# A change to a kernel

A Trainium2 kernel in raw Bass. Each change is traced through the code before it is run; then its result is given, and at the end why.

## The inputs

From the reference program:

~~~python
D_MODEL = 1024
BATCH = 1
SEQ = 256
DEPTH = 2
GRID_W = 64
N_HEADS = 16
HEAD_DIM = D_MODEL // N_HEADS
MAX_WIN_ROWS = 8
WIN_COLS = 16
COL_QBLOCK = 16
COL_BAND = COL_QBLOCK + WIN_COLS
NEG_INF = -1e30
CONV_WIDTH = 3
PEER_HEADS = 8
PEER_N_KEYS = 128
PEER_N_EXPERTS = PEER_N_KEYS * PEER_N_KEYS
PEER_TOPK = 16
PEER_KEY_DIM = 256
PEER_HALF_DIM = PEER_KEY_DIM // 2
PEER_TOK_CHUNK = 128
N_MIXERS = 2
RMS_EPS = 1e-6
HEAD_DIM_2 = 64
ROPE_THETA = 10000.0
NORM_EPS = 1e-6
Q_BLOCK = 128
NEG_INF_2 = -1e30
FORCE_SELECT = 1e9
NSA_HEADS = 8
NSA_KV_GROUPS = 2
NSA_HEADS_PER_GROUP = NSA_HEADS // NSA_KV_GROUPS
NSA_CMP_LEN = 32
NSA_CMP_STRIDE = 16
NSA_SEL_LEN = 64
NSA_SEL_TOPK = 16
NSA_WINDOW = 512
NSA_BRANCHES = 3
MOBA_HEADS = 8
MOBA_BLOCK = 256
MOBA_TOPK = 3
MEM_LEN = 256
MEM_HEADS = 4
RET_HEADS = 4
RET_QK_DIM = D_MODEL // RET_HEADS
RET_V_DIM = 2 * D_MODEL // RET_HEADS
RET_CHUNK = 128
NSA_Q_W = NSA_HEADS * HEAD_DIM_2
NSA_KV_W = NSA_KV_GROUPS * HEAD_DIM_2
def setup_inputs(seed=0):
    out = dict(first_inputs(seed))
    for name, value in second_inputs(seed + 1).items():
        if name != "x":
            out[name + "_2"] = value
    return out
def setup_inputs(seed=0):
    import zlib
    import numpy as np
    out = dict(_drawn_inputs(seed))
    spreads = {}
    factors = {'norm_ffn': 4.047,
     'l0_norm_g_2': 8.0,
     'l0_nsa_gate_b_2': 8.0,
     'l0_cmp_pe_k_2': 8.0,
     'l0_cmp_pe_v_2': 3.538,
     'l1_norm_g_2': 2.773,
     'l1_w_mem_kv_2': 3.07,
     'mem_norm_g_2': 8.0,
     'final_norm_g_2': 2.791}
    for name, (base, spread) in spreads.items():
        noise = np.random.default_rng([zlib.crc32(name.encode()), seed]).standard_normal(out[name].shape)
        drawn = base * np.exp(spread * noise) if base else spread * noise
        out[name] = jnp.asarray(drawn.astype(out[name].dtype))
    for name, factor in factors.items():
        out[name] = (out[name] * factor).astype(out[name].dtype)
    return out
~~~

## The kernel

This version passes the check below. Parts that the changes do not touch are left out, as marked.

~~~python
import math
from contextlib import ExitStack
import numpy as np
import concourse.bass as bass
from concourse import mybir
F32 = mybir.dt.float32
F32R = mybir.dt.float32r
BF16 = mybir.dt.bfloat16
U32 = mybir.dt.uint32
I32 = mybir.dt.int32
ALU = mybir.AluOpType
ACT = mybir.ActivationFunctionType
AX = mybir.AxisListType.X
P = 128
SEQ, D = 256, 1024
TT = SEQ // P
KT = D // P
# ... lines 18 to 22 left out
NA_HEADS, HEAD = 16, 64
PEER_HEADS, N_KEYS, TOPK = 8, 128, 16
# ... lines 25 to 65 left out
assert O_YT + ODD_OUT // P * SEQ <= O_T + 2 * SEQ and O_YT_LOW + ODD_OUT // P * SEQ <= E_TMP
UNIT = 1024
UKT = 2
RAW, SPLIT = 4, 2
# ... lines 70 to 73 left out
FIRST, SLOTS = 72, 54
EXP_TILES, SUM_TILES, CHOICE_TILES = (26, 54), (30, 59), (34, 62)
# ... lines 76 to 83 left out
def tiles_before(q):
    return FIRST + q * SLOTS // QUADS + 1
# ... lines 86 to 90 left out
        self.at = {}
# ... lines 92 to 94 left out
    def add(self, name, count=1, own=True, ring="all"):
# ... lines 96 to 167 left out
      for a in range(NA_HEADS) if at[a] == n]
def na_steps(n):
    return [k for k, (kind, a) in enumerate(NA) if {"S": NA_S, "T": NA_T, "O": NA_O}[kind][a] == n]
EVEN_T_TILES = (8, 7, 9, 0, 1, 10, 2, 3, 4, 5, 6)
EVEN_ROPED = (0, 2, 4, 6, 6, 8, 10, 10, 12, 12, 0)
for _n in range(37):
    if even_heads_at(_n):
        EVEN_PLAN.setdefault((_n // 4, _n % 4), []).insert(0, ("ev", _n))
for _s in range(MEM_HEADS + LAG["O"]):
    ODD_PLAN.setdefault((5 + (_s + 1) // 4, (_s + 1) % 4), []).append(("om", _s))
def build(nc, d, out):
    ctx = ExitStack()
    with ctx:
        def sb(name, shape, dt=F32):
            return ctx.enter_context(nc.sbuf_tensor(name, shape, dt))
        sems = {}
        def sem(name):
            if name not in sems:
                sems[name] = ctx.enter_context(nc.semaphore(name))
            return sems[name]
        place_at = [(nc.sbuf_base + 63) // 64 * 64]
        def place(name, shape, dt=F32, at=None):
            size = math.prod(shape[1:]) * (2 if dt == BF16 else 4)
            if at is None:
                at = place_at[0]
                place_at[0] += (size + 63) // 64 * 64
            place_of[name] = at
            return nc.alloc_sbuf_tensor_at(name, list(shape), dt, offset=at)
        place_of = {}
        resid = place("resid", [P, TT, D])
        xh, xl = place("xh", [P, KT, SEQ], F32R), place("xl", [P, KT, SEQ], F32R)
        raw = place("raw", [P, RAW, UNIT])
        wh, wl = place("wh", [P, SPLIT, UNIT], F32R), place("wl", [P, SPLIT, UNIT], F32R)
        arena = place("arena", [P, ARENA])
        aux = place("aux", [P, 7456])
        ident = place("ident", [P, P])
        gains = place("gains", [P, len(NORMS), KT])
        small = place("small", [P, 64])
        convw = place("convw", [P, KT, 3])
        pos_i = place("pos_i", [P, TT], I32)
        gate_b = place("gate_b", [P, 24])
        pe_k = place("pe_k", [P, CMP_LEN])
        pe_v = place("pe_v", [P, CMP_LEN])
        w2k = place("w2k", [P, 2, HEAD])
        w2v = place("w2v", [P, HEAD])
        ret_stats = place("ret_stats", [P, RET_HEADS * TT, 2])
        bn = place("bn", [P, TT, 6])
        assert place_at[0] <= nc.sbuf_usable_end, (place_at[0], nc.sbuf_usable_end)
        def parts(name, words, tiles):
            size = tiles * SEQ
            return [place(f"{name}_{p}", [P, tiles, SEQ], F32R, place_of["arena"] + 4 * (words + k * size))
                    for k, p in enumerate("hl")]
        x_raw = parts("x_raw", 0, KT)
        na_out = parts("na_out", L_OT, KT)
        conv_out = parts("conv_out", C_YT, KT)
        mem_in_T = parts("mem_in", E_T, KT)
        ev_out = parts("ev_out", E_YT, EVEN_OUT // P)
# ... lines 225 to 230 stand in the diff
        weight_high = place("weight_high", [P, SEQ], F32, at)
        at += 4 * SEQ
        key_pairs = place("key_pairs", [P, SEQ, 2, 2], BF16, at)
        at += 2 * 4 * SEQ
        rest_pairs = place("rest_pairs", [P, 2, SEQ, 2], BF16, at)
        at += 2 * 4 * SEQ
        onehot = place("onehot", [P, RING, QUAD, 2, N_KEYS], BF16, at)
        at += 2 * RING * QUAD * 2 * N_KEYS
# ... lines 239 to 244 stand in the diff
        banks = [ctx.enter_context(nc.psum_tensor(f"bank{b}", [P, 512], F32)) for b in range(8)]
        def view(off, *shape):
            n = math.prod(shape)
            names = "abcd"[:len(shape)]
            v = arena[:, off:off + n]
            if len(shape) == 1:
                return v
            return v.rearrange(f"p ({' '.join(names)}) -> p {' '.join(names)}",
                               **{c: s for c, s in zip(names[1:], shape[1:])})
        def aux_view(off, *shape):
            n = math.prod(shape)
            names = "abcd"[:len(shape)]
            v = aux[:, off:off + n]
            if len(shape) == 1:
                return v
            return v.rearrange(f"p ({' '.join(names)}) -> p {' '.join(names)}",
                               **{c: s for c, s in zip(names[1:], shape[1:])})
        J = Jobs()
        units = []
        first_unit, chunk_end = {}, {}
        def weight(name, w, cols, order=None, chunks=None, rows=None):
            first_unit[name], chunk_end[name] = len(units), []
            for c0, n in chunks or [(c * CHUNK, min(CHUNK, cols - c * CHUNK)) for c in order or range(-(-cols // CHUNK))]:
                for k0 in (g * UKT * P for g in rows or range(w.shape[0] // (UKT * P))):
                    units.append((w[k0:k0 + UKT * P, c0:c0 + n].rearrange("(k p) n -> p k n", p=P), UKT, n))
                chunk_end[name].append(len(units))
        def weight_in(name, w, order):
# ... lines 272 to 326 left out
        def add_jobs(name, chunks, plan):
            for c in range(chunks + 1):
                if c < chunks:
                    J.add(name, 2, own=False, ring="projection")
                for u in range(KT // UKT):
# ... lines 332 to 359 left out
        def bank(j):
            return banks[J.bank[j]]
        filled = [sem(f"bank{b}_filled") for b in range(8)]
        read = [sem(f"bank{b}_read") for b in range(8)]
        def wait_filled(eng, j):
            if j in unit_of:
                eng.wait_ge(units_used, unit_of[j])
# ... lines 367 to 370 left out
        counts = {}
        def count(name):
            counts[name] = counts.get(name, 0) + 1
            return counts[name]
        const_loaded = sem("const_loaded")
        N_CONST = 11
        norm_loaded = sem("identity_and_gains_loaded")
        x_loaded = [sem(f"x{t}_loaded") for t in range(TT)]
        half_done = sem("down_first_half_done")
        landed = [sem(f"raw{s}_landed") for s in range(RAW)]
        hi_ready, lo_ready = sem("unit_high_ready"), sem("unit_low_ready")
        units_used = sem("units_used")
        x_whole, x_high, x_low = sem("x_whole"), sem("x_high"), sem("x_low")
        extra_loaded = {n: sem(f"{n}_loaded") for n in ("bias0", "bias1", "bias2", "bias3", "keys", "cmpw", "decay", "gain", "mem", "masks", "lanes")}
        residual_ready = sem("residual_ready")
        RES = {n: i + 1 for i, n in enumerate(("wo", "peer0", "conv", "peer1", "between", "even", "odd"))}
        dve_step, act_step = sem("dve_step"), sem("act_step")
        squared, scale_ready = sem("norm_squared"), sem("norm_scale_ready")
        exponent = sem("exponent_set")
        summed, row_scale = sem("norm_summed"), sem("norm_row_scale")
        ret_shifted = sem("ret_variance_shifted")
        ret_var, ret_scale = sem("ret_variance"), sem("ret_scale")
        scores_shifted, weights_ready = sem("scores_shifted"), sem("weights_ready")
        top_ready, top_exp = sem("top_ready"), sem("top_exp")
        top_split = sem("choices_split")
        onehots, first_weighted = sem("onehots_ready"), sem("first_keys_weighted")
        rests_weighted = sem("first_keys_weighted_by_rests")
# ... lines 398 to 403 stand in the diff
        cmp_ready, cmp_exp_in, cmp_exp = sem("cmp_ready"), sem("cmp_exp_in"), sem("cmp_exp")
        tables = sem("rope_tables")
        stored_out = sem("output_stored")
        nsa_gate = sem("nsa_gate")
        silu_done = sem("silu_done")
        ret_ready = sem("ret_scores_ready")
        conv_ready = sem("conv_ready")
        final_ready, final_scaled, final_gained = sem("final_ready"), sem("final_scaled"), sem("final_gained")
        gate_in = sem("gate_in")
        first_bank = sem("last_unit_first_bank")
        angle_ready = sem("angle_ready")
        def unit_wait(base, i):
            return i * 4 + base
        def split_groups():
            order, n = {}, 0
            for name, count_ in (("norm_attn", 4), ("na_oT", 4), ("norm_peer0", 4), ("rescaled0", 4), ("norm_conv", 4), ("conv", 4),
                                 ("norm_peer1", 4), ("rescaled1", 4), ("norm_mem", 4), ("norm_even", 4), ("even_yT", 5),
                                 ("norm_odd", 4), ("odd_yT", 9)):
                order[name] = n
                n += count_
            return order
        XG = split_groups()
        s_buf = aux_view(0, 3, TT, SEQ)
        pT_buf = aux_view(1536, 2, 2 * TT, P)
        na_s, na_pT = aux_view(0, 6, TT, SEQ), aux_view(3072, 6, 2 * TT, P)
        ev_s, ev_pT = aux_view(0, 4, TT, SEQ), aux_view(5408, 4, 2 * TT, P)
        def scores_of(name, n):
# ... lines 431 to 449 left out
        acts = view(0, N_KEYS, SEQ)
# ... lines 451 to 478 left out
        na_q, na_k = view(L_QT, KT, SEQ), view(L_KT, KT, SEQ)
# ... lines 480 to 534 left out
        def _(sp):
            for t in range(TT):
                sp.dma_start(resid[:, t, :], d["x"][t * P:(t + 1) * P, :]).then_inc(x_loaded[t], 16)
            def load(n):
                src, kts, cols = units[n]
                if n >= RAW:
                    sp.wait_ge(lo_ready, n - RAW + 1)
                dst = raw[:, n % RAW, 0:kts * cols].rearrange("p (k n) -> p k n", k=kts)
                sp.dma_start(dst, src).then_inc(landed[n % RAW], 16)
            n = 0
            while n < len(units):
# ... lines 546 to 550 left out
                for name in ("w_upT", "w_down"):
                    with sp.Fori(0, N_KEYS // RAW) as i:
                        for k in range(RAW):
                            sp.wait_ge(lo_ready, unit_wait(n + k - RAW + 1, i))
                            src = d[name][bass.ds(i * RAW + (layer * N_KEYS + k), 1)]
# ... lines 556 to 566 left out
        def _(pool):
            def const(dst, src):
                pool.dma_start(dst, src).then_inc(const_loaded, 16)
# ... lines 570 to 586 left out
                    summed_up(pool.tensor_scalar(small[:, 4:6], small[:, 4:6], math.sqrt(D), None, ALU.mult))
                    pool.tensor_tensor(token, small[:, 4:6], small[:, 62:64], ALU.mult).then_inc(row_scale, 1)
                else:
                    pool.tensor_scalar(token, small[:, 4:6], math.sqrt(D), None, ALU.mult).then_inc(row_scale, 1)
            pool.memset(small[:, 58:60], -0.5).then_inc(exponent, 1)
            pool.wait_ge(exponent, 1)
            row_scales("attn")
            const(convw[:], d["conv_w"])
            const(pos_i[:], d["positions"])
            const(gate_b[:], d["gate_b"].partition_broadcast(P))
            const(pe_k[:], d["pe_k"])
            const(pe_v[:], d["pe_v"])
            for dup in range(2):
                const(w2k[dup * HEAD:(dup + 1) * HEAD, 0, :], d["w2_k"])
                const(w2k[dup * HEAD:(dup + 1) * HEAD, 1, :], d["w2_k"])
            const(w2v[0:HEAD, :], d["w2_v"])
            const(w2v[HEAD:P, :], d["w2_v"])
            for g in range(4):
                pool.wait_ge(units_used, 1 + 5 * g)
                pool.dma_start(na_bias[:, 4 * g:4 * g + 4], d["na_bias"][:, 4 * g:4 * g + 4])\
                    .then_inc(extra_loaded[f"bias{g}"], 16)
            def dump(name):
                if DEBUG:
                    pool.wait_ge(residual_ready, 4 * RES[name])
                    pool.dma_start(d["dbg"][RES[name] - 1], resid[:]).then_inc(sem("dbg"), 16)
            for layer, done in enumerate(("wo", "conv")):
                row_scales(f"peer{layer}")
                pool.dma_start(view(P_KEYS, HP, N_KEYS), d["keysT"][layer])\
# ... lines 615 to 620 stand in the diff
                    pool.dma_start(gain_bc, d["norm_final"].partition_broadcast(P)).then_inc(extra_loaded["gain"], 16)
                    pool.dma_start(inv_freq, d["c_inv_freq"].partition_broadcast(P)).then_inc(extra_loaded["masks"], 16)
                    pool.dma_start(causal, d["c_causal"]).then_inc(extra_loaded["masks"], 16)
                    pool.dma_start(cmp_mask, d["c_cmp_mask"]).then_inc(extra_loaded["masks"], 16)
                    pool.wait_ge(units_used, first_unit["down1"] + HALF)
                    for t in range(TT):
                        pool.dma_start(view(0, TT, D)[:, t, :], d["mem"][t * P:(t + 1) * P, :])\
                            .then_inc(extra_loaded["mem"], 16)
                    row_scales("mem")
                row_scales(("conv", "between")[layer])
                dump(("peer0", "peer1")[layer])
            row_scales("even")
            for kv in "kv":
                pool.dma_start(w1[kv], d[f"w1_{kv}"]).then_inc(extra_loaded["cmpw"], 16)
            dump("between")
            row_scales("odd")
            pool.dma_start(decay, d["c_decay"]).then_inc(extra_loaded["decay"], 16)
            pool.dma_start(gain_bc, d["final_norm"].partition_broadcast(P)).then_inc(extra_loaded["gain"], 16)
            dump("even")
            for n in range(TT * RET_HEADS):
                pool.wait_ge(ret_var, n + 1)
                if n:
                    pool.wait_ge(ret_scale, n)
                pool.tensor_scalar(small[:, 4:5], ret_stats[:, n, 1:2], EPS, None, ALU.add).then_inc(ret_shifted, 1)
                pool.wait_ge(ret_shifted, n + 1)
                pool.tensor_tensor(small[:, 30 + n:31 + n], small[:, 4:5], small[:, 58:59], ALU.pow)\
                    .then_inc(ret_scale, 1)
# ... lines 648 to 650 left out
        def _(pe):
            at = [0]
            def take(name, k):
                j = J.of(name, k)
                assert j == at[0], (name, k, j, at[0])
# ... lines 656 to 695 left out
            def project(name, forms, lhs, tiles=KT, k=0, after=lambda u: None, ready=None, by_bank=False):
                for form in forms:
                    js = [take(name, k), take(name, k + 1)]
                    k += 2
                    for k0 in range(0, tiles, UKT):
# ... lines 701 to 704 left out
                        w = [t[:, n % SPLIT, 0:UKT * cols].rearrange("p (k n) -> p k n", k=UKT) for t in (wh, wl)]
                        if by_bank and k0 + UKT == tiles:
                            pe.wait_ge(hi_ready, n + 1)
                            pe.wait_ge(lo_ready, n + 1)
                            for b in range(2):
                                for part, xp in ((0, 0), (0, 1), (1, 0)):
                                    for kk in range(UKT):
                                        last = pe.matmul(bank(js[b])[:, 0:cols], lhsT=lhs[xp][:, k0 + kk, b * P:(b + 1) * P],
                                                         rhs=w[part][:, kk, :], start=False, stop=part == 1 and kk == UKT - 1,
                                                         skip_group_check=True)
                                if b == 0:
                                    last.then_inc(first_bank, 1)
                            last.then_inc(units_used, 1)
                            unit[0] += 1
                            continue
                        for part in range(2):
                            pe.wait_ge((hi_ready, lo_ready)[part], n + 1)
                            for kk in range(UKT):
                                kt = k0 + kk
                                for xp in range(2 - part):
                                    x = lhs[xp]
                                    flags = {"start": kt == 0 and part == 0 and xp == 0,
                                             "stop": kt == tiles - 1 and part == 1, "skip_group_check": True}
# ... lines 728 to 743 left out
                        last.then_inc(units_used, 1)
                        unit[0] += 1
                        after(k0 // UKT)
            def project_in(name, lhs, order, after, ready):
                js = [take(name, k) for k in range(4)]
                tiles = max(u for c, u in order) * UKT + UKT
                for i, (c, u) in enumerate(order):
                    n = unit[0]
                    ready(u * UKT)
                    w = [t[:, n % SPLIT, :].rearrange("p (k n) -> p k n", k=UKT) for t in (wh, wl)]
                    for part in range(2):
                        pe.wait_ge((hi_ready, lo_ready)[part], n + 1)
                        for kk in range(UKT):
                            kt = u * UKT + kk
                            for xp in range(2 - part):
                                for b in range(2):
                                    last = pe.matmul(bank(js[2 * c + b])[:, :], lhsT=lhs[xp][:, kt, b * P:(b + 1) * P],
                                                     rhs=w[part][:, kk, :], start=kt == 0 and part == 0 and xp == 0,
                                                     stop=kt == tiles - 1 and part == 1, skip_group_check=True)
                    last.then_inc(units_used, 1)
# ... lines 764 to 786 left out
                                                 lhsT=turned_of(name, base + a)[:, weight_tiles(family).index((kt, t)), :],
                                                 rhs=v[kt], start=(kt == 0), stop=(kt == n - 1))
                    done(last, j)
            def peer(layer):
                for c in range(4):
                    def after(u):
                        if 4 * c + u == 0:
                            turn(f"peer{layer}", ("wo", "conv")[layer], (2, 3))
                        elif 4 * c + u == ROWS_AFTER:
                            turn_rows(f"rows{layer}", f"peer{layer}")
                    project(f"query{layer}", "T", x_raw, k=2 * c, after=after, ready=norm_parts(f"peer{layer}"))
                qT = view(P_QT, HP, SEQ)
                keys = view(P_KEYS, HP, N_KEYS)
                pe.wait_ge(extra_loaded["keys"], 16 * (layer + 1))
                for k in range(8):
                    t, q = k // 4, k % 4
                    j = take(f"scores{layer}", k)
                    for i in range(2):
                        wait_read(pe, J.of(f"query{layer}", 2 * q + i))
                    for i in range(4):
                        last = pe.matmul(bank(j)[:, i * P:(i + 1) * P], lhsT=qT[:, 4 * q + i, t * P:(t + 1) * P],
                                         rhs=keys[:, 4 * q + i, :], start=True, stop=True)
                    done(last, j)
                u0, d0 = first_unit[f"up{layer}"], first_unit[f"down{layer}"]
                for k in range(4, 8):
                    wait_read(pe, J.of(f"query{layer}", k))
                split_ready(f"rescaled{layer}", 4)
                q0 = QUADS * layer
# ... lines 815 to 822 stand in the diff
                            for xp in range(2 - part):
                                last = pe.matmul(banks[b][:, 0:SEQ], lhsT=w[part][:, k, :], rhs=x_in[xp][:, k, :],
                                                 start=(k == 0 and part == 0 and xp == 0), stop=(k == KT - 1 and part == 1))
                    last.then_inc(units_used, 1)
                def down(t, i=0, start=False, stop=False):
                    n = d0 + t
                    g = [x[:, t % SPLIT, :] for x in (gh, gl)]
                    for part in range(2):
                        pe.wait_ge((hi_ready, lo_ready)[part], unit_wait(n + 1, i))
                        w = (wh, wl)[part][:, n % SPLIT, :]
                        for gp in range(2 - part):
                            if part == 0:
                                pe.wait_ge((g_high, g_low)[gp], unit_wait(N_KEYS * layer + t + 1, i))
                            for m in range(TT):
                                for h in range(2):
                                    last = pe.matmul(banks[4 + 2 * m + h][:, :], lhsT=g[gp][:, m * P:(m + 1) * P],
                                                     rhs=w[:, h * 512:(h + 1) * 512],
                                                     start=start and part == 0 and gp == 0, stop=stop and part == 1)
                    last.then_inc(units_used, 1)
                def router(q):
                    pe.wait_ge(first_weighted, q0 + q + 1)
                    pe.wait_ge(rests_weighted, q0 + q + 1)
                    if q >= OUTS:
                        pe.wait_ge(weighted, q0 + q - OUTS + 1)
                    for c in range(QUAD):
                        for p in range(3):
                            last = pe.matmul(banks[2 + q % OUTS][:, c * N_KEYS:(c + 1) * N_KEYS],
                                             lhsT=onehot[:, q % RING, c, 1, :], rhs=first[:, q % FIRSTS, p, c, :],
# ... lines 851 to 861 left out
                for k in range(2):
                    with pe.Fori(0, (CHOICE_TILES[k] - at) // 4) as i:
# ... lines 864 to 867 left out
                with pe.Fori(0, (FIRST - 2 - at) // 4) as i:
                    for t in range(at, at + 4):
                        up(t, i)
                for t in range(FIRST - 2, FIRST):
                    up(t)
                for k in range(N_KEYS - FIRST):
                    up(FIRST + k)
# ... lines 875 to 878 left out
                with pe.Fori(1, HALF // 4) as i:
                    for k in range(4):
                        down(k, i)
                if layer == 1:
                    with pe.Fori(HALF // 4, 3 * HALF // 8) as i:
# ... lines 884 to 886 left out
                with pe.Fori((3 * HALF // 8) if layer else HALF // 4, N_KEYS // 4 - 1) as i:
# ... lines 888 to 892 left out
                for h in range(2):
                    for t in pair:
                        g = [x[:, t % SPLIT, :] for x in (gh, gl)]
                        for part in range(2):
                            if h == 0:
                                pe.wait_ge((hi_ready, lo_ready)[part], d0 + t + 1)
                            w = (wh, wl)[part][:, (d0 + t) % SPLIT, :]
                            for gp in range(2 - part):
                                if h == 0 and part == 0:
                                    pe.wait_ge((g_high, g_low)[gp], N_KEYS * layer + t + 1)
                                for m in range(TT):
                                    last = pe.matmul(banks[4 + 2 * m + h][:, :], lhsT=g[gp][:, m * P:(m + 1) * P],
                                                     rhs=w[:, h * 512:(h + 1) * 512], start=False, stop=part == 1 and t == pair[1])
                        if h == 1:
                            last.then_inc(units_used, 1)
# ... lines 908 to 1106 left out
            assert at[0] == len(J.bank)
        @block.scalar
        def _(act):
# ... lines 1110 to 1112 left out
            def evac(dst, j, src=None, func=ACT.Copy, scale=1.0):
                wait_filled(act, j)
                act.activation(dst, bank(j)[:, :] if src is None else src, func, scale=scale).then_inc(read[J.bank[j]], 1)
                wait_read(act, j)
            issued = [0]
            def high(n, i=0):
                kts, cols = (1, UNIT) if units[n] is None else units[n][1:]
                act.wait_ge(landed[n % RAW], i * 16 + 16 * (n // RAW + 1))
                if n >= SPLIT:
                    act.wait_ge(units_used, unit_wait(n - SPLIT + 1, i))
                act.activation(wh[:, n % SPLIT, 0:kts * cols], raw[:, n % RAW, 0:kts * cols], ACT.Copy)\
                    .then_inc(hi_ready, 1)
            def highs(end, ahead=SPLIT):
                while issued[0] < min(end + ahead, len(units)):
                    high(issued[0])
                    issued[0] += 1
            def split_x(name, dst, count_=4, whole=None, some=None):
                for g in range(count_) if some is None else some:
                    n = XG[name] + g
                    if whole is None:
                        j = J.of(name, g)
                        wait_filled(act, j)
                        act.activation(dst[0][:, 2 * g:2 * g + 2, :].rearrange("p a b -> p (a b)"), bank(j)[:, :],
                                       ACT.Copy).then_inc(x_high, 1)
                    else:
                        act.wait_ge(x_whole, whole(g)[0])
                        act.activation(whole(g)[1], whole(g)[2], ACT.Copy).then_inc(x_high, 1)
            def norm_split(name, dst=x_in, some=None):
                t0 = SPLITS.index(name) * 4
                def whole(g):
                    t, k0 = g % 2, (g // 2) * 4
                    return (t0 + g + 1, dst[0][:, k0:k0 + 4, t * P:(t + 1) * P],
                            x_tmp[:, g].rearrange("p (k q) -> p k q", k=4))
                split_x(name if name.startswith("rescaled") else f"norm_{name}", dst, whole=whole, some=some)
# ... lines 1147 to 1154 left out
            def turnover(name, after, turned, end, dst):
                highs(turned)
                norm_split(name, dst, (0, 1))
# ... lines 1158 to 1162 left out
                norm_split(name, dst, (2, 3))
# ... lines 1164 to 1179 left out
                            row = scores_of(name, n)[:, t, 0:key_tiles(family, t) * P]
                            ins = act.activation(row, row, ACT.Exp,
                                                 bias=small[:, 8 + (n % 4) * 2 + t:9 + (n % 4) * 2 + t],
                                                 accum_out=sums_of(name, n)[:, t:t + 1])
                            if t == 0:
                                step(ins)
                        ins.then_inc(weights_ready, 1)
                        act.wait_ge(weights_ready, n + 1)
                    elif kind == "T":
                        j, w = J.of(name, order.index(("T", a))), len(weight_tiles(family)) * P
                        evac(turned_of(name, n).rearrange("p a b -> p (a b)")[:, 0:w], j, bank(j)[:, 0:w])
            def peer(layer):
                qT = view(P_QT, HP, SEQ)
                query = first_unit[f"query{layer}"]
                for k in range(8):
                    if k == 4:
                        norm_split(f"rescaled{layer}", some=(0, 1))
                        highs(query + ROWS_AFTER + 2)
                        highs(query + ROWS_AFTER + 3)
                        norm_split(f"rescaled{layer}", some=(2, 3))
                    highs(unit_of[J.of(f"query{layer}", k)])
                    evac(qT[:, 2 * k:2 * k + 2, :].rearrange("p a b -> p (a b)"), J.of(f"query{layer}", k))
                sc = view(P_SC, TT, HP, N_KEYS)
                act.wait_ge(row_scale, ROW_SCALES.index(f"peer{layer}") + 1)
                for k in range(8):
                    t, q = k // 4, k % 4
                    evac(sc[:, t, 4 * q:4 * q + 4, :].rearrange("p a b -> p (a b)"), J.of(f"scores{layer}", k),
# ... lines 1207 to 1225 stand in the diff
                    act.activation(g, g, ACT.Exp).then_inc(top_exp, 1)
                at = 0
# ... lines 1228 to 1236 stand in the diff
                    n = QUAD * quads_before(t)
                    act.wait_ge(units_used, u0 + t + 1)
                    if t >= FIRST + 3:
                        act.wait_ge(late_weighted, late0 + t - FIRST - 2)
                    if n:
                        ins = act.activation(late[:, t % 2, 0:n], banks[t % 2][:, 0:n], ACT.Gelu)
                    if n < SEQ:
                        ins = act.activation(acts[:, t, n:SEQ], banks[t % 2][:, n:SEQ], ACT.Gelu)
                    ins.then_inc(gelu_done, 1)
                def weigh_first(q):
                    act.wait_ge(onehots, q0 + q + 1)
                    if q >= FIRSTS:
                        act.wait_ge(products, q0 + q - FIRSTS + 1)
                    for c in range(QUAD):
                        c0 = q * QUAD + c
                        ins = act.activation(first[:, q % FIRSTS, 0, c, :], onehot[:, q % RING, c, 0, :], ACT.Copy,
                                             scale=weight_high[:, c0:c0 + 1])
                    ins.then_inc(first_weighted, 1)
                def hold(q):
                    n = tiles_before(q)
                    act.wait_ge(products, q0 + q + 1)
                    act.activation(acts[:, n:N_KEYS, q * QUAD:(q + 1) * QUAD],
                                   banks[2 + q % OUTS].rearrange("p (c i) -> p i c", c=QUAD)[:, n:N_KEYS, :], ACT.Copy)\
                        .then_inc(held, 1)
                def gated_high(t, i=0):
                    if t >= SPLIT or not isinstance(i, int):
                        act.wait_ge(units_used, unit_wait(d0 + t - SPLIT + 1, i))
                    src = acts[:, bass.ds(i * 4 + t, 1), :].rearrange("p a b -> p (a b)")
                    act.activation(gh[:, t % SPLIT, :], src, ACT.Copy).then_inc(g_high, 1)
                for q in quads_in(0):
                    weigh_first(q)
                for k in range(N_KEYS - FIRST):
                    late_gelu(FIRST + k)
                    if FIRST + k == N_KEYS - 2:
# ... lines 1271 to 1274 left out
                    high(u0 + FIRST + k + SPLIT)
# ... lines 1276 to 1278 left out
                act.wait_ge(late_weighted, late0 + N_KEYS - FIRST - 1)
                def gated_tiles(t0, t1):
                    with act.Fori(0, (t1 - t0) // 4) as i:
                        for k in range(t0, t0 + 4):
                            high(d0 + k, i)
                            gated_high(k, i)
                    for t in range(t1 - (t1 - t0) % 4, t1):
                        high(d0 + t)
                        gated_high(t)
                if layer == 0:
                    gated_tiles(SPLIT, N_KEYS)
                else:
                    gated_tiles(SPLIT, TRIG + 42)
# ... lines 1292 to 1377 left out
            cT = view(C_C, KT, SEQ)
            for h in range(2):
# ... lines 1380 to 1384 left out
                for g in range(2 * h, 2 * h + 2):
                    act.wait_ge(conv_ready, g + 1)
                    act.activation(conv_out[0][:, 2 * g:2 * g + 2], view(C_Y, KT, SEQ)[:, 2 * g:2 * g + 2], ACT.Copy)\
# ... lines 1388 to 1412 left out
            for c in range(len(EVEN_COLS) + 1):
                for u in range(KT // UKT):
                    if c < len(EVEN_COLS):
                        highs(first_unit["even_in"] + KT // UKT * c + u + 1)
                        if u == KT // UKT - 1:
# ... lines 1418 to 1426 left out
            for c, cols in enumerate(ODD_CHUNKS):
                for u in range(KT // UKT):
                    highs(first_unit["odd_in"] + KT // UKT * c + u + 1)
                    if u == KT // UKT - 1:
# ... lines 1431 to 1444 left out
            for t in range(TT):
                act.activation(final[:, t, CHUNK:D], final[:, t, CHUNK:D], ACT.Copy, scale=small[:, 6 + t:7 + t])\
                    .then_inc(final_scaled, 1)
        @block.vector
        def _(dve):
# ... lines 1450 to 1460 left out
            def low(n, i=0):
                kts, cols = (1, UNIT) if units[n] is None else units[n][1:]
                dve.wait_ge(hi_ready, unit_wait(n + 1, i))
                tt(wl[:, n % SPLIT, 0:kts * cols], raw[:, n % RAW, 0:kts * cols],
                   wh[:, n % SPLIT, 0:kts * cols].bitcast(F32), ALU.subtract).then_inc(lo_ready, 1)
            def lows(end, ahead=SPLIT):
# ... lines 1467 to 1469 left out
            def split_low(name, dst, count_, some=None):
                for g in range(count_) if some is None else some:
                    n, j = XG[name] + g, J.of(name, g)
                    dve.wait_ge(x_high, n + 1)
                    hi = dst[0][:, 2 * g:2 * g + 2, :].rearrange("p a b -> p (a b)")
                    lo = dst[1][:, 2 * g:2 * g + 2, :].rearrange("p a b -> p (a b)")
# ... lines 1476 to 1494 left out
            def lower(name, g, dst):
# ... lines 1496 to 1498 left out
                tell(tt(dst[1][:, k0:k0 + 4, t * P:(t + 1) * P], turned(g),
                        dst[0][:, k0:k0 + 4, t * P:(t + 1) * P].bitcast(F32), ALU.subtract), x_low, x0 + g + 1)
# ... lines 1501 to 1507 left out
            def turnover(name, out_name, start, turn, end, dst):
# ... lines 1509 to 1513 left out
                for g in range(2):
                    lower(name, g, dst)
# ... lines 1516 to 1520 left out
                for g in range(2, 4):
                    lower(name, g, dst)
            def norm_parts(name, then=None, dst=x_in):
                whole(name, 0)
                whole(name, 1)
                lower(name, 0, dst)
                whole(name, 2)
                lower(name, 1, dst)
# ... lines 1529 to 1531 left out
                lower(name, 2, dst)
                lower(name, 3, dst)
# ... lines 1534 to 1589 left out
            def peer(layer):
                u0, d0 = first_unit[f"up{layer}"], first_unit[f"down{layer}"]
# ... lines 1592 to 1600 left out
                lows(u0)
                sc = view(P_SC, TT, HP, N_KEYS)
                spent, tile, turned_to = [0], [SPLIT], [0]
                def advance():
                    low(u0 + tile[0])
                    tile[0] += 1
                    spent[0] = 0
                    for t in range(TT):
                        if tile[0] == SUM_TILES[t]:
                            assert turned_to[0] > t
# ... lines 1611 to 1618 left out
                def between(ns):
                    spent[0] += ns
                    if spent[0] >= LOW_EVERY and tile[0] < FIRST - 2:
# ... lines 1622 to 1640 left out
                assert off[0] + P // 2 <= ARENA
                rounded = place(f"rounded{layer}", [P, P], BF16, place_of["arena"] + 4 * off[0])
                keys_at = place_of["arena"] + 4 * P_KEYS
                pick = place(f"pick{layer}", [P, HK, TOPK], BF16, keys_at)
                places = place(f"places{layer}", [P, 2, HK, 2], BF16, keys_at + 2 * HK * TOPK)
                key_of = place(f"key_of{layer}", [P, PEER_HEADS, 2, TOPK], BF16, keys_at + 2 * HK * TOPK + 8 * HK)
                assert 2 * HK * TOPK + 8 * HK + 2 * HP * TOPK <= 4 * HP * N_KEYS
# ... lines 1648 to 1741 left out
                while tile[0] < FIRST - 1:
# ... lines 1743 to 1761 left out
                def weigh(q):
                    n = tiles_before(q)
                    dve.wait_ge(held, q0 + q + 1)
                    dve.wait_ge(gelu_done, N_KEYS * layer + n)
                    a = acts[:, 0:n, q * QUAD:(q + 1) * QUAD]
                    tt(a, banks[2 + q % OUTS].rearrange("p (c i) -> p i c", c=QUAD)[:, 0:n, :], a, ALU.mult)\
                        .then_inc(weighted, 1)
                def late_weigh(t):
                    n = QUAD * quads_before(t)
                    dve.wait_ge(gelu_done, N_KEYS * layer + t + 1)
                    dve.wait_ge(held, q0 + quads_before(t))
                    a = acts[:, t, 0:n]
                    tt(a, late[:, t % 2, 0:n], a, ALU.mult).then_inc(late_weighted, 1)
                def gated_low(t, i=0):
                    dve.wait_ge(g_high, unit_wait(N_KEYS * layer + t + 1, i))
                    src = acts[:, bass.ds(i * 4 + t, 1), :].rearrange("p a b -> p (a b)")
                    tt(gl[:, t % SPLIT, :], src, gh[:, t % SPLIT, :].bitcast(F32), ALU.subtract).then_inc(g_low, 1)
                for q in quads_in(0):
                    build(q)
                low(u0 + FIRST - 1)
                low(u0 + FIRST)
                for k in range(N_KEYS - FIRST):
                    for q in quads_in(k + 1):
                        build(q)
                    low(u0 + FIRST + k + 1)
                    if k:
                        for q in quads_in(k - 1):
                            weigh(q)
                        if k > 1:
                            late_weigh(FIRST + k - 1)
                gated_low(0)
                late_weigh(N_KEYS - 1)
                def gated_tiles(t0, t1):
                    with dve.Fori(0, (t1 - t0) // 4) as i:
# ... lines 1796 to 1803 left out
                else:
# ... lines 1805 to 1827 left out
                    norm_parts("mem", dst=mem_in_T)
                    gated_tiles(MEM_SPLIT, N_KEYS)
                issued[0] = d0 + N_KEYS
                def add_down(c, t):
                    if c == 0:
                        dve.wait_ge(half_done, layer + 1)
                    else:
                        dve.wait_ge(units_used, d0 + N_KEYS)
                    r = resid[:, t, c * CHUNK:(c + 1) * CHUNK]
                    updated(tt(r, banks[4 + 2 * t + c][:, :], r, ALU.add))
# ... lines 1838 to 1903 left out
            u = view(C_U, KT, SEQ + 2)
            step(dve.memset(u[:, :, 0:1], 0.0))
            step(dve.memset(u[:, :, SEQ + 1:SEQ + 2], 0.0))
            cT, y = view(C_C, KT, SEQ), view(C_Y, KT, SEQ)
# ... lines 1908 to 1911 left out
            for h in range(2):
# ... lines 1913 to 1924 left out
                for i in range(4):
# ... lines 1926 to 1929 left out
                    lows(first_unit["conv_in"] + KT // UKT * (3 * h + 2) + i + 1)
# ... lines 1931 to 1968 left out
            def rope(dst, src, heads, hd, f0, dups=1):
# ... lines 1970 to 2096 left out
            def ev_finish(a, j, r):
# ... lines 2098 to 2103 left out
                for t in range(TT):
                    o = bank(j)[:, t * HEAD:(t + 1) * HEAD]
                    if name in ("nsa_s", "nsa_w"):
                        dst = nsa_o[:, t, h * HEAD:(h + 1) * HEAD]
                        ins = stt(dst, o, r[:, t:t + 1], dst, ALU.mult, ALU.add)
                    elif name == "moba":
                        ins = ts(moba_o[:, t, h * HEAD:(h + 1) * HEAD], o, r[:, t:t + 1], None, ALU.mult)
                    else:
                        z = EVEN["ez"] + h * HEAD
                        dst = ev_proj[:, t, z:z + HEAD]
                        ins = stt(dst, o, r[:, t:t + 1], dst, ALU.mult, ALU.mult)
                read_out(ins, j)
            for c in range(len(EVEN_COLS) + 1):
                for u in range(KT // UKT):
                    even_heads(c, u)
                    if c < len(EVEN_COLS):
                        lows(first_unit["even_in"] + KT // UKT * c + u + 1)
# ... lines 2121 to 2123 left out
            def om_finish(a, j, r):
                if a == 0:
                    dve.wait_ge(silu_done, 4)
                for t in range(TT):
                    z = ODD["ez"] + a * HEAD
                    dst = od_proj[:, t, z:z + HEAD]
                    ins = stt(dst, bank(j)[:, t * HEAD:(t + 1) * HEAD], r[:, t:t + 1], dst, ALU.mult, ALU.mult)
                read_out(ins, j)
            def odd_steps(c, u):
                for kind, k in ODD_PLAN.get((c, u), ()):
                    if kind == "rope":
# ... lines 2135 to 2137 left out
                        dst = (o_q, o_k)[k // 4][:, t, hh * 512:(hh + 1) * 512]
                        rope(None, (t, [as_heads(dst, RET_QK)], od_proj[:, t, a:a + 512]), 2, RET_QK, ROPE)
# ... lines 2140 to 2180 left out
            for c in range(len(ODD_CHUNKS)):
                for u in range(KT // UKT):
                    odd_heads(c, u)
                    lows(first_unit["odd_in"] + KT // UKT * c + u + 1)
# ... lines 2185 to 2232 left out
def kernel(**inputs):
# ... lines 2234 to 2238 left out
    arrays = {
        "x": i["x"][0], "mem": i["mem_2"][0],
        "positions": i["positions_2"].reshape(TT, P).T,
        "gains": gains.reshape(len(NORMS), KT, P).transpose(2, 0, 1),
# ... lines 2243 to 2246 left out
        "conv_w": i["conv_w_conv"][0].reshape(3, KT, P).transpose(2, 1, 0),
        "peer_w_query": i["peer_w_query"],
        "keysT": i["peer_sub_keys"].reshape(2, HP, N_KEYS, P).transpose(0, 3, 1, 2),
        "w_upT": i["peer_w_up"].reshape(2 * N_KEYS, N_KEYS, KT, P).transpose(0, 3, 2, 1).reshape(2 * N_KEYS, P, KT * N_KEYS),
# ... lines 2251 to 2272 left out
~~~

## The check

Each version is built for the chip and then run in the instruction-level simulator with its race detector on. The run must end, and the outputs must be finite and agree with the reference within bounds. A version can fail by a data race, a semaphore race, a deadlock, NaN or inf, wrong values, a read of memory that it has not written, or a refusal by the build. The simulator fills memory that was never written with NaN and refuses most reads of bytes that still belong to an earlier tile.

## Change 1, to the kernel above

~~~diff
--- before.py
+++ after.py
@@ -225,6 +225,8 @@
         od_out = [place(f"od_out_{p}", [P, ODD_OUT // P, SEQ], F32R, place_of["arena"] + 4 * words)
                   for p, words in zip("hl", (O_YT, O_YT_LOW))]
         x_in = [xh, xl]
+        assert place_of["xl"] == place_of["xh"] + 4 * KT * SEQ
+        x_both = place("x_both", [P, 2, KT, SEQ], F32R, place_of["xh"])
         at = place_of["aux"]
         lanes = place("lanes", [P, N_KEYS], BF16, at)
         at += 2 * N_KEYS
@@ -239,6 +241,7 @@
         first = place("first", [P, FIRSTS, 3, QUAD, N_KEYS], BF16, at)
         at += 2 * FIRSTS * 3 * QUAD * N_KEYS
         late = place("late", [P, 2, SEQ], F32, at)
+        halves = place("halves", [P, 2, SEQ], F32, at)
         at += 4 * 2 * SEQ
         gh, gl = (place(n, [P, SPLIT, SEQ], F32R, at + k * 4 * SPLIT * SEQ) for k, n in enumerate(("gh", "gl")))
         assert at + 8 * SPLIT * SEQ <= place_of["ident"]
@@ -398,6 +401,7 @@
         products, weighted = sem("router_products"), sem("experts_weighted")
         held, late_weighted = sem("router_weights_held"), sem("late_experts_weighted")
         gelu_done = sem("gelu_done")
+        up_copied, up_summed = sem("up_halves_copied"), sem("up_halves_summed")
         g_high, g_low = sem("gated_high"), sem("gated_low")
         y_ready = sem("gated_y_ready")
         roped = sem("roped")
@@ -615,6 +619,11 @@
                     .then_inc(extra_loaded["keys"], 16)
                 pool.wait_ge(x_low, XG[f"rescaled{layer}"] + 4)
                 pool.dma_start(lanes[:], d["c_lanes"].partition_broadcast(P)).then_inc(extra_loaded["lanes"], 16)
+                with pool.Fori(0, FIRST // 4) as i:
+                    for t in range(4):
+                        pool.wait_ge(up_copied, unit_wait(FIRST * layer + t + 1, i))
+                        pool.tensor_tensor(acts[:, bass.ds(i * 4 + t, 1), :].rearrange("p a b -> p (a b)"), halves[:, 0], halves[:, 1], ALU.add)\
+                            .then_inc(up_summed, 1)
                 dump(done)
                 if layer == 1:
                     pool.wait_ge(weighted, QUADS * (layer + 1))
@@ -815,8 +824,21 @@
                 def up(t, i=0):
                     n, b = u0 + t, t % 2
                     w = [x[:, n % SPLIT, :].rearrange("p (k e) -> p k e", k=KT) for x in (wh, wl)]
-                    if t >= 2 or not isinstance(i, int):
-                        pe.wait_ge(gelu_done, unit_wait(N_KEYS * layer + t - 1, i))
+                    if t >= FIRST + 2:
+                        pe.wait_ge(gelu_done, N_KEYS * layer + t - 1)
+                    elif t >= 2 or not isinstance(i, int):
+                        pe.wait_ge(up_copied, unit_wait(FIRST * layer + t - 1, i))
+                    if t < FIRST:
+                        pe.wait_ge(hi_ready, unit_wait(n + 1, i))
+                        for k in range(KT):
+                            pe.matmul(banks[b].rearrange("p (a b) -> p a b", a=2), lhsT=w[0][:, k, :], rhs=x_both[:, :, k, :],
+                                      start=k == 0, stop=False, skip_group_check=True)
+                        pe.wait_ge(lo_ready, unit_wait(n + 1, i))
+                        for k in range(KT):
+                            last = pe.matmul(banks[b][:, 0:SEQ], lhsT=w[1][:, k, :], rhs=xh[:, k, :], start=False, stop=k == KT - 1,
+                                             skip_group_check=True)
+                        last.then_inc(units_used, 1)
+                        return
                     for part in range(2):
                         pe.wait_ge((hi_ready, lo_ready)[part], unit_wait(n + 1, i))
                         for k in range(KT):
@@ -1207,19 +1229,24 @@
                          scale=token[:, t:t + 1])
                 u0, d0 = first_unit[f"up{layer}"], first_unit[f"down{layer}"]
                 assert issued[0] == u0 + SPLIT
+                def copy_halves(t, i=0):
+                    act.wait_ge(units_used, unit_wait(u0 + t + 1, i))
+                    act.activation(halves[:].rearrange("p a b -> p (a b)"), banks[t % 2][:, :], ACT.Copy).then_inc(up_copied, 1)
                 def gelu(t, i=0):
-                    act.wait_ge(units_used, unit_wait(u0 + t + 1, i))
+                    act.wait_ge(up_summed, unit_wait(FIRST * layer + t + 1, i))
                     dst = acts[:, bass.ds(i * 4 + t, 1), :].rearrange("p a b -> p (a b)")
-                    act.activation(dst, banks[t % 2][:, 0:SEQ], ACT.Gelu).then_inc(gelu_done, 1)
+                    act.activation(dst, dst, ACT.Gelu).then_inc(gelu_done, 1)
                 def tiles(t0, t1):
                     first = t0 + (t1 - t0) % 4
                     for t in range(t0, first):
+                        copy_halves(t)
+                        high(u0 + t + SPLIT)
                         gelu(t)
-                        high(u0 + t + SPLIT)
                     with act.Fori(0, (t1 - first) // 4) as i:
                         for k in range(first, first + 4):
+                            copy_halves(k, i)
+                            high(u0 + k + SPLIT, i)
                             gelu(k, i)
-                            high(u0 + k + SPLIT, i)
                 def exponent(t):
                     act.wait_ge(top_ready, 4 * layer + 2 * t + 1)
                     g = top_out(t, 2)
@@ -1228,9 +1255,7 @@
                 for t in range(TT):
                     tiles(at, EXP_TILES[t])
                     exponent(t)
-                    high(u0 + EXP_TILES[t] + SPLIT)
-                    gelu(EXP_TILES[t])
-                    at = EXP_TILES[t] + 1
+                    at = EXP_TILES[t]
                 tiles(at, FIRST)
                 q0, late0 = QUADS * layer, (N_KEYS - FIRST - 1) * layer
                 def late_gelu(t):
~~~

### Trace

1. The diff, hunk by hunk.
- Hunk 1: `x_both`, F32R [P, 2, KT, SEQ], placed on the bytes of `xh` and `xl`.
- Hunk 2: `halves`, F32 [P, 2, SEQ], placed on the bytes of `late`.
- Hunk 3: semaphores `up_copied`, `up_summed`.
- Hunk 4: a GpSimd loop of 72 adds per layer, `halves[:, 0] + halves[:, 1]` into `acts[:, t]`.
- Hunk 5: TensorE `up(t)` for t < 72 writes all 512 columns of `banks[t % 2]` from `x_both`, and waits on `up_copied`.
- Hunk 6: ScalarE `copy_halves`; `gelu` runs in place on `acts` behind `up_summed`.
- Hunk 7: tiles 26 and 54 now go through `tiles`.

2. Space. `xh` is 8 × 256 × 4 = 8192 bytes, a multiple of 64, so `xl` starts 8192 bytes on and the new assert holds. `x_both` covers 16384 bytes, exactly the two. `halves` has 2048 bytes, the size of `late`, and `at` advances once. Nothing grows.

3. New matmuls. `rhs=x_both[:, :, k, :]` is [128, 2, 256], with a step of 2048 elements inside the partition row. The output is [128, 2, 256], 512 fp32 columns, one bank. The operand is F32R like `xh`. The values come from writes under the names `xh` and `xl` (`norm_split`, `lower`), ordered by `split_ready(f"rescaled{layer}", 4)` before the first `up`. No instruction writes under the name `x_both`. The check's refusal concerns bytes of an earlier tile; whether it touches a fixed-address alias is not decided by the printed lines, so this stays an open risk.

4. Accumulation. At k = 0, `start` clears the bank's written bits and the matmul writes all 512 columns. k = 1..7 add. The `w[1]` matmuls have `start=False` and add onto columns 0:256, whose bits are set. Columns 0:256 hold wh·xh + wl·xh, columns 256:512 hold wh·xl. Their sum is the three terms of the old code.

5. Bank reuse, layer 0. `up(t)` waits for `up_copied >= t - 1`, reached when `copy_halves(t - 2)`, the last reader of that bank, completes. Tile 2 waits for 1 (copy 0), tile 40 for 39 (copy 38), tile 71 for 70 (copy 69). Tiles 72 and 73 take the `elif` and wait for 71 and 72, copies 70 and 71; 72 is the layer's total and is reachable. Tile 74 waits for `gelu_done >= 73`: 72 early `gelu` increments plus `late_gelu(72)`, the reader of bank 0. In layer 1 the offsets are 72 and 128. A loop form of tile 0 would wait for 71 + 4i, reachable too. The bank side closes.

6. Tile counts on ScalarE. `tiles(0, 26)`: first = 2, tiles 0 and 1 plain, 6 trips for 2..25. `tiles(26, 54)`: 28 tiles, 7 trips. `tiles(54, 72)`: first = 56, tiles 54 and 55 plain, 4 trips for 56..71. That gives 72 copies and 72 `gelu`; GpSimd runs 18 × 4 = 72 adds. The removed block's `high` and `gelu` for tiles 26 and 54, with their `units_used` waits, reappear inside `tiles`. Bank parity `t % 2` is unchanged by 4i.

7. `halves` has one slot. Can `copy_halves(t + 1)` overwrite it while the add of tile t reads? ScalarE's queue per tile is copy, `high`, `gelu`. `gelu(t)` starts with `act.wait_ge(up_summed, t + 1)`, incremented on completion of add t, and `copy_halves(t + 1)` stands behind that wait. For t = 0 the wait is 1, for t = 40 it is 41, for t = 71 it is 72. The read after write is closed by `pool.wait_ge(up_copied, t + 1)`. `late_gelu(72)` writes `late` after `gelu(71)`'s wait for 72, so that alias is ordered too.

8. `halves` against VectorE's reads of `late` in layer 0. The first copy of layer 1 waits for `units_used >= u0 + 1`, behind all of `down0`. The `down` matmuls wait for `g_low` of later tiles, which VectorE issues after `late_weigh(N_KEYS - 1)`. The chain runs through printed waits.

9. Writes to `acts` move from ScalarE to GpSimd. `acts` is `view(0, N_KEYS, SEQ)`, whose bytes earlier hold `x_raw` and possibly other views. Add t follows copy t, which follows `units_used >= u0 + t + 1`, the wait the old `gelu` had, and copy t sits at the old place in ScalarE's queue, except that for tiles 26 and 54 it now stands ahead of one `high`. So everything ordered before the old write is ordered before the new one. Consecutive adds write different rows and read only ScalarE's output. All operands are fp32 in SBUF, legal on GpSimd. The register-offset output `bass.ds(i * 4 + t, 1)` on GpSimd is new; the Trainium skill does not say anything against or for it.

10. Semaphore steps. Can a waiter on `up_summed` be met by another increment? Add t + 1 needs copy t + 1, which follows `gelu(t)`'s wait, so increments are strictly sequenced. Copy t + 1 likewise follows completion of copy t through add t. Each value has one possible source.

11. Deadlock through GpSimd's queue. The loop sits after the `lanes` DMA and blocks what follows until copy 71. What follows in layer 0 is `row_scales("conv")`. In layer 1 it is the wait for `weighted`, then the later loads. All come after the early tiles anyway. Before the loop, GpSimd waits for `x_low` of `rescaled`, which TensorE also needs before `up(0)`. The printed lines show no cycle.

12. Deadlock through ScalarE. `exponent(0)` waits for `top_ready` after tile 25, as before. During it VectorE needs lows: `high(u0 + 27)` was issued in tile 25, as before. After it, the old order was `high(u0 + 28)` then `gelu(26)`; now `copy_halves(26)` comes first and waits for `units_used >= u0 + 27`. `high(u0 + 28)` itself waits for `u0 + 28 - 2 + 1 = u0 + 27`, the same value. `up(26)` needs `up_copied >= 25` and unit u0 + 26, both issued earlier. `high(u0 + t + 2)` precedes `gelu(t)`, so no high waits on the add of its own tile. The TensorE lines for CHOICE_TILES are in part left out; the bank they use and their waits cannot be traced.

13. In-place `gelu` reads what add t wrote, behind `up_summed`. `weigh(q)` waits for `gelu_done >= n`, whose count is unchanged at 128 per layer, with each increment following the same tile as before.

14. Weighing. Counts, bank reuse, accumulation and the single `halves` slot close on printed waits. The riskiest new access is the overwrite of `halves` by the next copy while GpSimd reads it, closed by `act.wait_ge(up_summed, ...)` in `gelu`. Possible but unshown faults, in order: a build refusal of the 3-D F32R matmul or GpSimd's dynamic slice, a refused read through the `x_both` alias, an interaction with the omitted TensorE lines. None is established, so the forecast is a pass.

Verdict before the run: it passes the check (chance of passing: 66 in 100).

### Result

The version read memory that it had not written, or went out of bounds.

~~~text
RuntimeError: Attempt to read data for sbuf tensor x_both_81 (id: 38) accessed memory that's potentially conflicting with
  - xh_50 (line 195, 
~~~

## Trying a fix

Step 3 left this open: the message, cut after `xh_50 (line 195,`, refuses the read of `x_both_81`. Only `rhs=x_both[:, :, k, :]` reads that name; the bytes were written as `xh` and `xl`. A repair must give all three one tensor. `halves` is written before its reads.

~~~diff
--- before.py
+++ after.py
@@ -196,5 +196,7 @@
         place_of = {}
         resid = place("resid", [P, TT, D])
-        xh, xl = place("xh", [P, KT, SEQ], F32R), place("xl", [P, KT, SEQ], F32R)
+        x_both = place("x_both", [P, 2, KT, SEQ], F32R)
+        xh, xl = x_both[:, 0], x_both[:, 1]
+        place_of["xh"], place_of["xl"] = place_of["x_both"], place_of["x_both"] + 4 * KT * SEQ
         raw = place("raw", [P, RAW, UNIT])
         wh, wl = place("wh", [P, SPLIT, UNIT], F32R), place("wl", [P, SPLIT, UNIT], F32R)
@@ -226,6 +228,4 @@
                   for p, words in zip("hl", (O_YT, O_YT_LOW))]
         x_in = [xh, xl]
-        assert place_of["xl"] == place_of["xh"] + 4 * KT * SEQ
-        x_both = place("x_both", [P, 2, KT, SEQ], F32R, place_of["xh"])
         at = place_of["aux"]
         lanes = place("lanes", [P, N_KEYS], BF16, at)
~~~

Writes through `xh` and `xl` now land in the tensor that the wide matmul reads, so the refusal goes. The 16384 bytes and every later address stay the same. Slices and `bitcast` work on views, as `view` shows, but a left-out line may use a tensor-only method of `xh`. The earlier start of writes to the bytes of `halves`, and the left-out router lines, could still hide a race; a pass is more likely. Chance of passing: 74 in 100.

The patched version passed the check.

The run confirms that one tensor behind `xh`, `xl` and `x_both` ends the refusal. The program does the same on the same addresses, so the patch only quiets the check and gives nothing up; it was not run on a chip. "A repair must give all three one tensor" is too strong: a copy into separate bytes would serve too, where there is room for it. No printed line needs the new `place_of` entries, which no run tested alone.

## Why change 1 failed

The rule comes from the check and the message: most reads are refused when their bytes were last written under another tensor, fixed-address placement included. The kernel before the change read these bytes through `x_in[xp]`, the names that wrote them.

By the code only the checker objects: the addresses coincide and `split_ready(f"rescaled{layer}", 4)` stands before the first `up`.

The trace in hindsight. Step 3 reached the fault and left it open as something "not decided by the printed lines". It did not apply the stated refusal to tensors placed at a fixed address. This kernel is raw Bass, and the tensors in question are placed at addresses, so the stated rule had to be applied to them. The printed writes go to `dst[0]` and `dst[1]` of `x_in`, and the read names `x_both`: a certain refusal on every schedule.

Step 14 ranked this second among its "possible but unshown faults" and named the `halves` overwrite as riskiest. Its first worry, a build refusal of the 3-D matmul or GpSimd's dynamic slice, was no fault: the run got to the simulator, and the patched version keeps both and passes. Its closing claim that none of the faults was established was the false step.

The counts of steps 2, 5, 6 and 7 hold on recount. Step 7 likely slipped in saying that `late_gelu(72)` writes `late`: `tiles_before(0)` is 73 and `late_weigh` first runs for tile 73, so the first such write likely comes with tile 73, though `quads_before` is left out. The ordering it claimed still holds.

To carry over. When a change places a new tensor at the address of existing ones to read them in another shape, check that every byte it reads was last written under the new name. If all writes use the old names, the simulator refuses most such reads, a matmul operand's as here included, even when the semaphores order them.
